# A change to a kernel

A Trainium2 kernel in Tile. Each change is traced through the code before it is run; then its result is given, and at the end why.

## The inputs

From the reference program:

~~~python
D_MODEL = 1024
BATCH = 1
SEQ = 1024
DEPTH = 1
CHUNK = 64
Q_BLOCK = 128
D_MIX = D_MODEL
SB_HEADS = 8
SB_HEAD_DIM = 64
DSA_HEADS = 8
DSA_HEAD_DIM = 64
DSA_KV_RANK = 128
IDX_HEADS = 8
IDX_DIM = 64
DSA_MAX_TOPK = 256
D_FF = 4 * D_MODEL
N_BUCKETS = 32
MAX_DISTANCE = 128
EPS = 1e-6
SB_QKV = 3 * SB_HEADS * SB_HEAD_DIM
DSA_Q = DSA_HEADS * DSA_KV_RANK
DSA_KV = DSA_KV_RANK
IDX_Q = IDX_HEADS * IDX_DIM
IDX_K = IDX_DIM
IDX_W = IDX_HEADS
D_IN_PROJ = SB_QKV + DSA_Q + DSA_KV + IDX_Q + IDX_K + IDX_W
SPLITS = [SB_QKV, SB_QKV + DSA_Q, SB_QKV + DSA_Q + DSA_KV,
          SB_QKV + DSA_Q + DSA_KV + IDX_Q, SB_QKV + DSA_Q + DSA_KV + IDX_Q + IDX_K]
kernel_name = "hybrid_stickbreak_dsa_adaln_trunk"
_drawn_inputs = setup_inputs
def setup_inputs(seed: int = 0) -> dict:
    key = jax.random.key(seed)
    ks = jax.random.split(key, 20)
    f32 = jnp.float32
    def nrm(k, shape, scale):
        return jax.random.normal(k, shape, f32) * scale
    def gain(k, shape):
        return 1.0 + 0.02 * jax.random.normal(k, shape, f32)
    return {
        "x": nrm(ks[0], (BATCH, SEQ, D_MODEL), 1.0),
        "c": nrm(ks[1], (BATCH, D_MODEL), 1.0),
        "w_mod": nrm(ks[2], (DEPTH, D_MODEL, 6 * D_MODEL), 0.5 * D_MODEL ** -0.5),
        "b_mod": nrm(ks[3], (DEPTH, 6 * D_MODEL), 0.02),
        "g_attn": gain(ks[4], (DEPTH, D_MODEL)),
        "w_in": nrm(ks[5], (DEPTH, D_MODEL, D_IN_PROJ), D_MODEL ** -0.5),
        "kv_norm_g": gain(ks[6], (DEPTH, DSA_KV_RANK)),
        "w_uv": nrm(ks[7], (DEPTH, DSA_HEADS, DSA_KV_RANK, DSA_HEAD_DIM), DSA_KV_RANK ** -0.5),
        "g_out_a": gain(ks[8], (DEPTH, SB_HEADS * SB_HEAD_DIM)),
        "g_out_b": gain(ks[9], (DEPTH, DSA_HEADS * DSA_HEAD_DIM)),
        "w_out": nrm(ks[10], (DEPTH, D_MIX, D_MODEL), D_MIX ** -0.5),
        "g_mlp": gain(ks[11], (DEPTH, D_MODEL)),
        "w_up": nrm(ks[12], (DEPTH, D_MODEL, D_FF), D_MODEL ** -0.5),
        "w_down": nrm(ks[13], (DEPTH, D_FF, D_MODEL), D_FF ** -0.5),
        "rel_bias": nrm(ks[14], (N_BUCKETS, DSA_HEADS), 0.2),
        "g_final": gain(ks[15], (D_MODEL,)),
    }
def setup_inputs(seed=0):
    import zlib
    import numpy as np
    out = dict(_drawn_inputs(seed))
    spreads = {}
    factors = {'g_attn': 5.461,
     'kv_norm_g': 8.0,
     'g_out_a': 8.0,
     'g_out_b': 8.0,
     'g_mlp': 6.756,
     'rel_bias': 5.292,
     'g_final': 2.839}
    for name, (base, spread) in spreads.items():
        noise = np.random.default_rng([zlib.crc32(name.encode()), seed]).standard_normal(out[name].shape)
        drawn = base * np.exp(spread * noise) if base else spread * noise
        out[name] = __import__('jax').numpy.asarray(drawn.astype(out[name].dtype))
    for name, factor in factors.items():
        out[name] = (out[name] * factor).astype(out[name].dtype)
    return out
~~~

## The kernel

This version passes the check below.

~~~python
from contextlib import ExitStack
import concourse.bass as bass
import concourse.tile as tile
from concourse import mybir
from concourse.masks import make_identity
from concourse._compat import with_exitstack
F32 = mybir.dt.float32
F32R = mybir.dt.float32r
BF16 = mybir.dt.bfloat16
I32 = mybir.dt.int32
AF = mybir.ActivationFunctionType
OP = mybir.AluOpType
PSUM = bass.MemoryType.PSUM
DRAM = bass.MemoryType.DRAM
P = 128
S = 1024
D = 1024
KT = 8
HD = 64
NB = 8
DFF = 4096
TOPK = 256
EPS = 1e-6
NEG = -1e30
LOW = -1e38
BIG = 3e38
C_Q, C_K, C_V, C_DQ, C_KV, C_IQ, C_IK = 0, 512, 1024, 1536, 2560, 2688, 3200
FFG = 4
DVE_BLOCKS, ACT_BLOCKS = (2, 3, 4, 5, 6), (7,)
TK0 = 2
OTB = 1
DEPTH = 1
TRB, AVB = 3, 1
DSL = 1
NBK = 0
PS_ACT, PS_POOL = (), (0, 1, 2, 3, 4, 5, 6)
MI = [2] * 8
MS = [0] * 2 + [1] * 30
DQ = [1] * 12 + [0] * 12 + [1, 0] * 4
TK = [1, 1, 2] * 10 + [1, 1]
DBG = {}
@with_exitstack
def tile_trunk(ctx: ExitStack, tc: tile.TileContext, x, w_mod, w_in, w_uv, w_out, w_up, w_down,
               rel_bias, onehot, cT, b_modT, b_mod, g_attnT, g_mlpT, g_oT, kv_gT, g_final, out):
    nc = tc.nc
    V, A, G, T, SY = nc.vector, nc.scalar, nc.gpsimd, nc.tensor, nc.sync
    def dbg(name, ap):
        if name in DBG:
            SY.dma_start(DBG[name], ap)
    cp = ctx.enter_context(tc.tile_pool(name="const", bufs=1))
    hp = ctx.enter_context(tc.tile_pool(name="hpool", bufs=32))
    wp = ctx.enter_context(tc.tile_pool(name="wpool", bufs=2))
    dp = ctx.enter_context(tc.tile_pool(name="dram", bufs=1, space=DRAM))
    c_sb = cp.tile([P, 8], F32, name="c_sb")
    A.dma_start(c_sb, cT)
    bmT = cp.tile([P, 48], F32, name="bmT")
    A.dma_start(bmT, b_modT)
    gaT = cp.tile([P, 8], F32, name="gaT")
    A.dma_start(gaT, g_attnT)
    ident = cp.tile([P, P], F32, name="ident")
    make_identity(nc, ident)
    identb = cp.tile([P, P], BF16, name="identb")
    V.tensor_copy(identb, ident)
    ones = cp.tile([P, 1], F32, name="ones")
    V.memset(ones, 1.0)
    mhalf = cp.tile([P, 1], F32, name="mhalf")
    V.memset(mhalf, -0.5)
    causal = cp.tile([P, P], BF16, name="causal")
    G.memset(causal, 0.0)
    G.affine_select(out=causal, in_=causal, compare_op=OP.is_gt, fill=NEG, base=0,
                    pattern=[[-1, P]], channel_multiplier=1)
    chunkm = cp.tile([P, P], BF16, name="chunkm")
    V.memset(chunkm, 0.0)
    V.memset(chunkm[0:64, 64:128], NEG)
    modT = cp.tile([P, 48], F32, name="modT")
    c_act = cp.tile([P, 8], F32, name="c_act")
    A.activation(c_act, c_sb, AF.Sigmoid)
    V.tensor_tensor(c_act, c_act, c_sb, op=OP.mult)
    def rstd(dst, ss, n):
        G.tensor_scalar(dst, ss, 1.0 / n, EPS, op0=OP.mult, op1=OP.add)
        G.tensor_tensor(dst, dst, mhalf[:, 0:1], op=OP.pow)
    def row_rstd(ps, cols, sqs, n, st):
        nt = sqs[0].shape[1] // P
        row_rstd1(cols, sqs, n, st)
        row_rstd2(ps, nt, st)
    def row_rstd1(cols, sqs, n, st):
        nt = sqs[0].shape[1] // P
        for j in range(nt):
            for t, sq in enumerate(sqs):
                T.matmul(cols[:, j:j + 1], sq[:, j * P:(j + 1) * P], ones[:, 0:1], start=t == 0, stop=t == len(sqs) - 1)
        V.tensor_scalar(st[:, 0:nt], cols[:, 0:nt], 1.0 / n, EPS, op0=OP.mult, op1=OP.add)
        G.tensor_tensor(st[:, 0:nt], st[:, 0:nt], mhalf[:, 0:1].to_broadcast([P, nt]), op=OP.pow)
    def row_rstd2(ps, nt, st):
        for j in range(nt):
            T.matmul(ps[:, j * P:(j + 1) * P], st[:, j:j + 1].to_broadcast([P, P]), ident, start=True, stop=True)
    def split(hi, lo, src, hi_eng=None, lo_eng=None):
        if hi_eng is V:
            V.tensor_copy(hi, src)
        else:
            A.activation(hi, src, AF.Copy)
        (lo_eng or V).tensor_tensor(lo, src, hi.bitcast(F32), op=OP.subtract)
    def load_split(shape, src, name, hi_tag=None, lo_tag=None, raw_tag=None, scale=None):
        hp_, ht, hb = hi_tag or (wp, "wh", 2)
        lp_, lt, lb = lo_tag or (wp, "wl", 2)
        rp_, rt, rb_ = raw_tag or (wp, "wr", 2)
        raw = rp_.tile(shape, F32, tag=rt, bufs=rb_, name=f"wr{name}")
        SY.dma_start(raw, src)
        hi = hp_.tile(shape, F32R, tag=ht, bufs=hb, name=f"wh{name}")
        lo = lp_.tile(shape, F32R, tag=lt, bufs=lb, name=f"wl{name}")
        if scale is not None:
            V.tensor_tensor(raw, raw, scale, op=OP.mult)
        A.activation(hi, raw, AF.Copy)
        G.tensor_tensor(lo, raw, hi.bitcast(F32), op=OP.subtract)
        return hi, lo
    def mm3(ps, ah, al, bh, bl, start, stop):
        T.matmul(ps, ah, bh, start=start, stop=False)
        T.matmul(ps, ah, bl, start=False, stop=False)
        T.matmul(ps, al, bh, start=False, stop=stop)
    scr = {n: dp.tile([P, S], F32, name=f"o_{n}") for n in range(8)}
    dqd = {h: dp.tile([P, S], F32, name=f"dq_{h}") for h in range(8)}
    biasd = dp.tile([8, 384], F32, name="biasd")
    x1d = dp.tile([S, D], F32, name="x1d")
    gate0d = dp.tile([1, D], F32, name="gate0d")
    hTh, hTl = {}, {}
    widths = {b: P * (b + 1) for b in range(NB)}
    with ExitStack() as pctx:
        bp = pctx.enter_context(tc.tile_pool(name="bpool", bufs=1))
        pp = pctx.enter_context(tc.tile_pool(name="psb", bufs=1, space=PSUM))
        def ztile(name):
            return pp.tile([P, S], F32, tag="z", bufs=2, name=name)
        def pjtile(name):
            return pp.tile([P, 512], F32, tag="tr", bufs=TRB, name=name)
        def trtile(name):
            return pp.tile([P, 512], F32, tag="tr", bufs=TRB, name=name)
        def avtile(name):
            return pp.tile([P, 512], F32, tag="av", bufs=AVB, name=name)
        def big(name, dt=F32):
            return bp.tile([P, S], dt, tag="wkL", bufs=4, name=name)
        def wktile(name, n):
            if n > 512:
                return big(name)
            return bp.tile([P, 512], F32, tag="wkS", bufs=4, name=name)
        def qktile(name):
            return bp.tile([P, S], F32R, tag="qk", bufs=6, name=name)
        def kltile(name):
            return bp.tile([P, S], F32R, tag="kl", bufs=2, name=name)
        def vtile(name):
            return bp.tile([P, 2, 4, P], F32R, tag="va", bufs=5, name=name)
        def zwin(n):
            if n <= 512:
                return 0, [(0, n)]
            return 512 - n // 2, [(0, n // 2), (n // 2, n)]
        wi = w_in.rearrange("(kt p) n -> p kt n", p=P)
        def wsplit(c0, name, m=P):
            return load_split([P, KT, m], wi[:, :, c0:c0 + m], name)
        def proj(ps, w, hf, m=P, c0=0, c1=512, kts=range(KT)):
            hi, lo = w
            for kt in kts:
                mm3(ps, hi[:, kt, :m], lo[:, kt, :m], hTh[kt, hf][:, c0:c1], hTl[kt, hf][:, c0:c1],
                    kt == 0, kt == KT - 1)
        xs = []
        for tt in range(8):
            xt = big(f"x{tt}") if tt < 4 else bp.tile([P, S], F32, tag="va", bufs=5, name=f"x{tt}")
            SY.dma_start(xt, x[tt * P:(tt + 1) * P, :])
            xs.append(xt)
        w_ik = wsplit(C_IK, "ik", 72)
        w_iq = wsplit(C_IQ, "iq0")
        wm = w_mod.rearrange("(kt p) n -> p kt n", p=P)
        raws = {}
        for kt in range(KT):
            for ct in (kt, 8 + kt):
                for u in range(2):
                    raws[ct, u] = hp.tile([P, 4, P], F32, tag="h", name=f"wm{ct}_{u}")
                    SY.dma_start(raws[ct, u], wm[:, 4 * u:4 * u + 4, ct * P:(ct + 1) * P])
        xnT = {}
        for hf in range(2):
            for t4 in range(4):
                tt = hf * 4 + t4
                xt = xs[tt]
                st = bp.tile([P, 2], F32, tag="st", bufs=4, name=f"xst{tt}")
                jk = bp.tile([P, D], mybir.dt.uint8, tag="jka", bufs=1, name=f"xjk{tt}")
                A.activation(jk, xt, AF.Square, accum_out=st[:, 0:1])
                rstd(st[:, 1:2], st[:, 0:1], D)
                V.tensor_scalar(xt, xt, st[:, 1:2], None, op0=OP.mult)
            for kt in range(KT):
                ps = trtile(f"xT{hf}_{kt}")
                for t4 in range(4):
                    T.transpose(ps[:, t4 * P:(t4 + 1) * P], xs[hf * 4 + t4][:, kt * P:(kt + 1) * P], ident)
                if hf == 0:
                    xnT[kt] = qktile(f"xnT{kt}") if kt < 6 else kltile(f"xnT{kt}")
                dst = xnT[kt].bitcast(F32)[:, hf * 512:(hf + 1) * 512]
                if kt % 2:
                    A.activation(dst, ps, AF.Copy)
                else:
                    V.tensor_copy(dst, ps)
        A1 = cp.tile([P, 8], F32, name="A1")
        ikps = ztile("ikps")
        iqps = ztile("iqps")
        for kt in range(KT):
            acc = bp.tile([P, 2, P], F32, tag="wt", bufs=2, name=f"macc{kt}")
            for s_, ct in ((1, 8 + kt), (0, kt)):
                for k in range(KT):
                    r = raws[ct, k // 4][:, k % 4, :]
                    if k == 0:
                        V.tensor_scalar(acc[:, s_, :], r, c_act[:, 0:1], None, op0=OP.mult)
                    else:
                        V.scalar_tensor_tensor(acc[:, s_, :], r, c_act[:, k:k + 1], acc[:, s_, :], op0=OP.mult, op1=OP.add)
            ps = trtile(f"pm{kt}")
            for s_ in range(2):
                T.matmul(ps[:, s_:s_ + 1], acc[:, s_, :], ones[:, 0:1], start=True, stop=True)
            V.tensor_tensor(modT[:, kt:kt + 1], ps[:, 0:1], bmT[:, kt:kt + 1], op=OP.add)
            V.tensor_tensor(modT[:, 8 + kt:9 + kt], ps[:, 1:2], bmT[:, 8 + kt:9 + kt], op=OP.add)
            V.scalar_tensor_tensor(A1[:, kt:kt + 1], modT[:, 8 + kt:9 + kt], 1.0, gaT[:, kt:kt + 1],
                                   op0=OP.add, op1=OP.mult)
            for hf in range(2):
                hTh[kt, hf] = hp.tile([P, 512], F32R, tag="h", name=f"hh{kt}_{hf}")
                hTl[kt, hf] = hp.tile([P, 512], F32R, tag="h", name=f"hl{kt}_{hf}")
                src = xnT[kt].bitcast(F32)[:, hf * 512:(hf + 1) * 512]
                A.activation(hTh[kt, hf], src, AF.Identity, bias=modT[:, kt:kt + 1], scale=A1[:, kt:kt + 1])
                A.activation(src, src, AF.Identity, bias=modT[:, kt:kt + 1], scale=A1[:, kt:kt + 1])
                G.tensor_tensor(hTl[kt, hf], src, hTh[kt, hf].bitcast(F32), op=OP.subtract)
            for hf in range(2):
                proj(ikps[:72, hf * 512:(hf + 1) * 512], w_ik, hf, 72, kts=(kt,))
            for hf, c0 in ((0, 256), (1, 0)):
                proj(iqps[:, hf * 512 + c0:(hf + 1) * 512], w_iq, hf, P, c0, 512, kts=(kt,))
        dbg("hTh0", hTh[0, 0].bitcast(F32))
        kvg = cp.tile([P, 1], F32, name="kvg")
        SY.dma_start(kvg, kv_gT)
        rb = cp.tile([32, 8], F32, name="rb")
        SY.dma_start(rb, rel_bias)
        ikd = qktile("ikd")
        ikl = kltile("ikl")
        iwT = big("iwT")
        for hf in range(2):
            cs = slice(hf * 512, hf * 512 + 512)
            ps = ikps[:, cs]
            A.activation(ikd[0:64, cs], ps[0:64], AF.Copy)
            A.activation(ikd[64:128, cs], ps[0:64], AF.Copy)
            A.activation(iwT[64:72, cs], ps[64:72], AF.Copy)
            V.tensor_tensor(ikl[0:64, cs], ps[0:64], ikd[0:64, cs].bitcast(F32), op=OP.subtract)
            V.tensor_tensor(ikl[64:128, cs], ps[0:64], ikd[0:64, cs].bitcast(F32), op=OP.subtract)
        iw = cp.tile([P, NB, 8], F32, name="iw")
        ps = avtile("iwps")
        for b in range(2, NB):
            T.transpose(ps[:, b * 8:b * 8 + 8], iwT[64:72, b * P:(b + 1) * P], ident[64:72, 64:72])
        V.tensor_scalar(iw[:, 2:, :], ps[:, 16:64].rearrange("p (b j) -> p b j", j=8), 8.0 ** -0.5, None, op0=OP.mult)
        sc24 = bp.tile([P, S], F32, name="sc24")
        sc = {2: sc24[:, 0:384], 4: sc24[:, 384:1024]}
        for b in (3, 5, 6, 7):
            sc[b] = bp.tile([P, widths[b]], F32, name=f"sc{b}")
        def stack_q(ps, cs, te, to):
            A.activation(te[0:64, cs], ps[0:64], AF.Copy)
            A.activation(to[64:128, cs], ps[64:128], AF.Copy)
            V.tensor_tensor(te[64:128, cs], ps[0:64], te[0:64, cs].bitcast(F32), op=OP.subtract)
            V.tensor_tensor(to[0:64, cs], ps[64:128], to[64:128, cs].bitcast(F32), op=OP.subtract)
        def qk2(z, qs, kd, kl, par, qc, n, mask=False):
            r = slice(64 * par, 64 * par + 64)
            off, parts = zwin(n)
            for c0, c1 in parts:
                dst = z[:, off + c0:off + c1]
                last = mask and c1 == n
                T.matmul(dst, qs[:, qc], kd[:, c0:c1], start=True, stop=False)
                T.matmul(dst, qs[r, qc], kl[r, c0:c1], start=False, stop=not last)
                if last:
                    T.matmul(z[:, off + n - P:off + n], identb, causal, start=False, stop=True)
            return z[:, off:off + n]
        def mod_piece(c, k2):
            c0 = 2048 + 512 * c
            if k2 == 0:
                macc2[c] = wktile(f"m2acc{c}", 512)
            acc = macc2[c]
            raw = bp.tile([P, 2, 512], F32, tag="va", bufs=5, name=f"m2raw{c}_{k2}")
            SY.dma_start(raw, wm[:, 2 * k2:2 * k2 + 2, c0:c0 + 512])
            for u in range(2):
                k = 2 * k2 + u
                if k == 0:
                    V.tensor_scalar(acc, raw[:, 0, :], c_act[:, 0:1], None, op0=OP.mult)
                else:
                    V.scalar_tensor_tensor(acc, raw[:, u, :], c_act[:, k:k + 1], acc, op0=OP.mult, op1=OP.add)
        def mod_finish(c):
            c0 = 2048 + 512 * c
            acc = macc2[c]
            ps = pjtile(f"m2ps{c}")
            if c < 2:
                row = wktile(f"m2row{c}", 512)[0:1, :]
                SY.dma_start(row, b_mod[None, c0:c0 + 512])
                T.matmul(ps[0:1, :], ones[:, 0:1], acc, start=True, stop=True)
                V.tensor_tensor(row, ps[0:1, :], row, op=OP.add)
                SY.dma_start(gate0d[:, c * 512:(c + 1) * 512], row)
            else:
                for j in range(4):
                    T.matmul(ps[:, j:j + 1], acc[:, j * P:(j + 1) * P], ones[:, 0:1], start=True, stop=True)
                t0 = 16 + 4 * c
                V.tensor_tensor(modT[:, t0:t0 + 4], ps[:, 0:4], bmT[:, t0:t0 + 4], op=OP.add)
        macc2 = {}
        mods = []
        for c in range(6):
            mods += [lambda c=c, k2=k2: mod_piece(c, k2) for k2 in range(4)] + [lambda c=c: mod_finish(c)]
        modi = iter(mods)
        def mod_some(n):
            for _ in range(n):
                s_ = next(modi, None)
                if s_:
                    s_()
        for t in range(4):
            te = qktile(f"iqe{t}")
            to = qktile(f"iqo{t}")
            w = wsplit(C_IQ + t * P, f"iq{t}") if t else None
            for hf, c0 in ((0, 256), (1, 0)):
                if t == 0:
                    ps = iqps[:, hf * 512:(hf + 1) * 512]
                else:
                    ps = pjtile(f"iq{t}_{hf}")
                    proj(ps[:, c0:512], w, hf, P, c0, 512)
                stack_q(ps[:, c0:512], slice(hf * 512 + c0, hf * 512 + 512), te, to)
            for par, qs in ((0, te), (1, to)):
                j = 2 * t + par
                for b in range(2, NB):
                    n = widths[b]
                    z = qk2(ztile(f"iz{j}_{b}"), qs, ikd, ikl, par, slice(b * P, (b + 1) * P), n)
                    r = wktile(f"ir{j}_{b}", n)
                    A.activation(r[:, :n], z, AF.Relu, scale=0.125)
                    if j == 0:
                        V.tensor_scalar(sc[b], r[:, :n], iw[:, b, 0:1], None, op0=OP.mult)
                    else:
                        V.scalar_tensor_tensor(sc[b], r[:, :n], iw[:, b, j:j + 1], sc[b], op0=OP.mult, op1=OP.add)
                mod_some(MI[j])
        for b in range(2, NB):
            V.memset(sc[b][0:64, widths[b] - 64:], LOW)
            dbg(f"sc{b}", sc[b])
        mk = {b: bp.tile([P, widths[b]], BF16, name=f"mk{b}") for b in range(2, NB)}
        where = {b: (0, j) for j, b in enumerate(DVE_BLOCKS)}
        where.update({b: (b, 0) for b in ACT_BLOCKS})
        thr, cnt, fb = {}, {}, {}
        for g in (0,) + ACT_BLOCKS:
            k = 1 if g else len(DVE_BLOCKS)
            thr[g] = cp.tile([P, k], I32, name=f"thr{g}")
            cnt[g] = cp.tile([P, k], F32, name=f"cnt{g}")
            fb[g] = cp.tile([P, k], I32, name=f"fb{g}")
            V.memset(thr[g], 0)
        def thr_of(b):
            g, j = where[b]
            return thr[g].bitcast(F32)[:, j:j + 1], cnt[g][:, j:j + 1]
        def count(b, op):
            t, c = thr_of(b)
            jk = bp.tile([P, S], mybir.dt.uint8, tag="jk", bufs=1, name=f"tk_jk{b}")
            V.tensor_scalar(jk[:, :widths[b]], sc[b], t, 0.5 - TOPK, op0=op, op1=OP.add, accum_out=c)
        def topk_step(i):
            for g in (0,) + ACT_BLOCKS:
                if g == 0:
                    for b in DVE_BLOCKS:
                        count(b, OP.is_ge)
                    V.tensor_scalar(fb[g], cnt[g].bitcast(I32), 31, i if i < 31 else 0, op1=OP.logical_shift_left,
                                    op0=OP.logical_shift_right if i < 31 else OP.arith_shift_right)
                    first = 1 << 30
                else:
                    jk = bp.tile([P, S], mybir.dt.uint8, tag="jka", bufs=1, name=f"tk_jka{g}")
                    A.activation(jk[:, :widths[g]], sc[g], AF.Sign, bias=thr[g].bitcast(F32), accum_out=cnt[g])
                    V.tensor_scalar(fb[g], cnt[g], 2 * TOPK - 1.5 - widths[g], 2.0 ** i if i < 31 else -1.0,
                                    op0=OP.is_lt, op1=OP.mult)
                    first = (1 << 30) | (-1 << 31)
                if i == 31:
                    V.tensor_scalar(thr[g], fb[g], 0, first, op0=OP.arith_shift_right, op1=OP.bitwise_xor)
                    continue
                V.scalar_tensor_tensor(thr[g], fb[g], (1 << i) >> 1, thr[g], op0=OP.bitwise_or, op1=OP.bitwise_xor)
        def topk_mask(b):
            n = widths[b]
            t, c = thr_of(b)
            eq = wktile(f"eq{b}", n)[:, :n]
            cs = wktile(f"cs{b}", n)[:, :n]
            if b in ACT_BLOCKS:
                V.tensor_scalar(t, t, -1.0, None, op0=OP.mult)
                nx = cp.tile([P, 2], F32, name=f"nx{b}")
                V.tensor_scalar(eq, sc[b], t, BIG, op0=OP.is_le, op1=OP.mult)
                V.tensor_tensor_reduce(cs, sc[b], eq, 1.0, BIG, OP.add, OP.min, nx[:, 0:1])
                jk = bp.tile([P, S], mybir.dt.uint8, tag="jk", bufs=1, name=f"tk_jn{b}")
                V.tensor_scalar(jk[:, :n], sc[b], nx[:, 0:1], 0.5 - TOPK, op0=OP.is_ge, op1=OP.add, accum_out=c)
                V.tensor_scalar(nx[:, 1:2], c, 0.0, None, op0=OP.is_gt)
                V.copy_predicated(t, nx[:, 1:2].bitcast(I32), nx[:, 0:1])
            count(b, OP.is_gt)
            V.tensor_scalar(c, c, -1.0, 0.5, op0=OP.mult, op1=OP.add)
            V.tensor_scalar(eq, sc[b], t, None, op0=OP.is_equal)
            V.tensor_tensor_scan(cs, eq, eq, 0.0, op0=OP.add, op1=OP.bypass)
            V.scalar_tensor_tensor(cs, cs, c, eq, op0=OP.is_le, op1=OP.mult)
            V.scalar_tensor_tensor(cs, sc[b], t, cs, op0=OP.is_gt, op1=OP.add)
            V.tensor_scalar(mk[b], cs, -1.0, -NEG, op0=OP.add, op1=OP.mult)
            dbg(f"mk{b}", mk[b])
        va = {}
        def v_split(vt, ps):
            pv = ps.rearrange("p (u h d) -> p u h d", u=2, h=4)
            A.activation(vt[:, :, :, 0:64], pv, AF.Copy)
            V.tensor_tensor(vt[:, :, :, 64:128], pv, vt[:, :, :, 0:64].bitcast(F32), op=OP.subtract)
        def v_group(g):
            c0 = C_V + g * 256
            ws = [load_split([P, 4, 256], wi[:, 4 * k2:4 * k2 + 4, c0:c0 + 256], f"v{g}_{k2}") for k2 in range(2)]
            for t2 in range(4):
                vt = vtile(f"va{g}_{t2}")
                ps = pjtile(f"v{g}_{t2}")
                for u in range(2):
                    tt = 2 * t2 + u
                    hf, t0 = tt // 4, (tt % 4) * P
                    for kt in range(KT):
                        hi, lo = ws[kt // 4]
                        mm3(ps[:, u * 256:(u + 1) * 256], hTh[kt, hf][:, t0:t0 + P], hTl[kt, hf][:, t0:t0 + P],
                            hi[:, kt % 4, :], lo[:, kt % 4, :], kt == 0, kt == KT - 1)
                v_split(vt, ps)
                va[g, t2] = vt
        def av_pair(i, w0, w1, vs, hh, ot, par, nm):
            ps = avtile(f"av{nm}_{i}")
            nk = 2 * i + 2
            for k0 in range(0, nk, 2):
                tr = trtile(f"tr{nm}_{i}_{k0}")
                last = k0 + 1 == nk - 1
                for u in range(2):
                    kt = k0 + u
                    half = last and u == 1
                    if not half:
                        T.transpose(tr[:, u * 256:u * 256 + P], w0[:, kt * P:(kt + 1) * P], ident)
                    o = u * 256 + (0 if half else P)
                    T.transpose(tr[:, o:o + P], w1[:, kt * P:(kt + 1) * P], ident)
                n = 384 if last else 512
                wt = bp.tile([P, 2, 512], F32R, tag="wt", bufs=2, name=f"wt{nm}_{i}_{k0}")
                A.activation(wt[:, 0, :n], tr[:, :n], AF.Copy)
                V.tensor_tensor(wt[:, 1, :n], tr[:, :n], wt[:, 0, :n].bitcast(F32), op=OP.subtract)
                for u in range(2):
                    kt = k0 + u
                    half = last and u == 1
                    dst = ps[:, P:256] if half else ps[:, 0:256]
                    vv = vs[kt // 2][:, kt % 2, hh, :]
                    for l in range(2):
                        rhs = wt[:, l, 256:384] if half else wt[:, l, u * 256:(u + 1) * 256]
                        T.matmul(dst, vv, rhs, start=kt == 0 and l == 0, stop=half and l == 1)
            tmp = bp.tile([64, 256], F32, tag="ot2", bufs=2, name=f"tm{nm}_{i}")
            A.activation(tmp, ps[64:128, 0:256], AF.Copy)
            V.tensor_tensor(ot[64 * par:64 * par + 64, i * 256:(i + 1) * 256], ps[0:64, 0:256], tmp, op=OP.add)
        def sb_project(pr):
            r = {}
            def start_q():
                r["w"] = wsplit(C_Q + pr * P, f"q{pr}")
                r["qe"], r["qo"] = qktile(f"qe{pr}"), qktile(f"qo{pr}")
            def half_q(hf):
                ps = pjtile(f"q{pr}_{hf}")
                proj(ps, r["w"], hf)
                stack_q(ps, slice(hf * 512, hf * 512 + 512), r["qe"], r["qo"])
            def start_k():
                r["w"] = wsplit(C_K + pr * P, f"k{pr}")
                r["ke"], r["ko"], r["kl"] = qktile(f"ke{pr}"), qktile(f"ko{pr}"), kltile(f"kl{pr}")
            def half_k(hf):
                ke, ko, kl = r["ke"], r["ko"], r["kl"]
                cs = slice(hf * 512, hf * 512 + 512)
                ps = pjtile(f"k{pr}_{hf}")
                proj(ps, r["w"], hf)
                for p0 in (0, 64):
                    A.activation(ke[p0:p0 + 64, cs], ps[0:64], AF.Copy)
                    A.activation(ko[p0:p0 + 64, cs], ps[64:128], AF.Copy)
                V.tensor_tensor(kl[0:64, cs], ps[0:64], ke[0:64, cs].bitcast(F32), op=OP.subtract)
                V.tensor_tensor(kl[64:128, cs], ps[64:128], ko[64:128, cs].bitcast(F32), op=OP.subtract)
            steps = [lambda: (start_q(), half_q(0)), lambda: half_q(1), None, None,
                     lambda: (start_k(), half_k(0)), lambda: half_k(1)]
            return r, steps
        def sb_weights(h, i, r):
            par = h % 2
            q, k = (r["qo"], r["ko"]) if par else (r["qe"], r["ke"])
            ws = []
            for b in (2 * i, 2 * i + 1):
                n = widths[b]
                z = qk2(ztile(f"sz{h}_{b}"), q, k, r["kl"], par, slice(b * P, (b + 1) * P), n, True)
                be = wktile(f"be{h}_{b}", n)
                m = wktile(f"m{h}_{b}", n)
                A.activation(m[:, :n], z, AF.Sigmoid, scale=-0.125)
                A.activation(be[:, :n], z, AF.Sigmoid, scale=0.125)
                V.tensor_tensor_scan(m[:, :n][:, ::-1], m[:, :n][:, ::-1], m[:, :n][:, ::-1], 1.0,
                                     op0=OP.mult, op1=OP.bypass)
                G.tensor_tensor(be[:, :n - 1], be[:, :n - 1], m[:, 1:n], op=OP.mult)
                ws.append(be)
            return ws
        kv = {}
        def kv_start():
            kv["w"] = wsplit(C_KV, "kv")
            kv["h"] = bp.tile([P, S], F32R, tag="sc24", name="kvh")
            kv["l"] = bp.tile([P, S], F32R, tag="sc7", name="kvl")
        def kv_half(hf):
            cs = slice(hf * 512, hf * 512 + 512)
            ps = pjtile(f"kv{hf}")
            proj(ps, kv["w"], hf)
            sq = wktile(f"kvsq{hf}", 512)
            kf = wktile(f"kvf{hf}", 512)
            A.activation(sq, ps, AF.Square)
            A.activation(kf, ps, AF.Copy)
            st = bp.tile([P, 4], F32, tag="st", bufs=4, name=f"kvst{hf}")
            rs = pjtile(f"kvrs{hf}")
            row_rstd(rs, avtile(f"kvss{hf}"), [sq], P, st)
            V.scalar_tensor_tensor(kf, kf, kvg[:, 0:1], rs, op0=OP.mult, op1=OP.mult)
            split(kv["h"][:, cs], kv["l"][:, cs], kf, A, G)
        def bias_table():
            oh = wktile("oh", 512)
            SY.dma_start(oh[0:32, 0:384], onehot)
            ps = avtile("bias")
            T.matmul(ps[0:8, 0:384], rb, oh[0:32, 0:384], start=True, stop=True)
            fb8 = wktile("fb8", 512)
            V.tensor_copy(fb8[0:8, 0:384], ps[0:8, 0:384])
            SY.dma_start(biasd, fb8[0:8, 0:384])
        vb = {}
        def vb_group(g):
            hi, lo = load_split([P, 4, 64], w_uv[4 * g:4 * g + 4].rearrange("h r d -> r h d"), f"u{g}")
            hi2, lo2 = hi.rearrange("p h d -> p (h d)"), lo.rearrange("p h d -> p (h d)")
            for t2 in range(4):
                vt = vtile(f"vb{g}_{t2}")
                ps = pjtile(f"vb{g}_{t2}")
                for u in range(2):
                    cs = slice((2 * t2 + u) * P, (2 * t2 + u + 1) * P)
                    mm3(ps[:, u * 256:(u + 1) * 256], kv["h"][:, cs], kv["l"][:, cs], hi2, lo2, True, True)
                v_split(vt, ps)
                vb[g, t2] = vt
        nbs = {}
        dqw = {}
        def dq_half(h, hf):
            if hf == 0:
                dqw[h] = wsplit(C_DQ + h * P, f"dq{h}")
            ps = pjtile(f"dq{h}_{hf}")
            proj(ps, dqw[h], hf)
            f = wktile(f"dqf{h}_{hf}", 512)
            A.activation(f, ps, AF.Copy, scale=P ** -0.5)
            SY.dma_start(dqd[h][:, hf * 512:(hf + 1) * 512], f)
        def ds_load(h):
            r = {}
            r["ql"] = qktile(f"dql{h}")
            raw = bp.tile([P, S], F32, tag="qk", bufs=6, name=f"dqr{h}")
            SY.dma_start(raw, dqd[h])
            r["qh"] = qktile(f"dqh{h}")
            split(r["qh"], r["ql"], raw, A, G)
            if h % 2 == 0:
                nb = bp.tile([P, 2, 256], F32, tag="sc6" if h % 4 else "sc5", name=f"nb{h}")
                src = bass.AP(tensor=biasd.tensor, offset=biasd[h:h + 1, 0:1].offset, ap=[[1, P], [384, 2], [1, 256]])
                SY.dma_start(nb, src)
                nbs[h], nbs[h + 1] = nb[:, 0, ::-1], nb[:, 1, ::-1]
            r["nb"] = nbs[h]
            return r
        def ds_weights(h, i, r):
            qh, ql, nb = r["qh"], r["ql"], r["nb"]
            ws = []
            for u in range(2):
                b = 2 * i + u
                n = widths[b]
                zt = ztile(f"dz{h}_{b}")
                qc = slice(b * P, (b + 1) * P)
                off, parts = zwin(n)
                nn = min(n, 256)
                nf = n - nn
                for c0, c1 in parts:
                    last = c1 == n
                    mm3(zt[:, off + c0:off + c1], qh[:, qc], ql[:, qc], kv["h"][:, c0:c1], kv["l"][:, c0:c1], True, not last)
                    if last and b < 2:
                        T.matmul(zt[:, off + n - P:off + n], identb, chunkm, start=False, stop=True)
                    elif last:
                        T.matmul(zt[:, off + nf:off + n], identb, mk[b][:, nf:], start=False, stop=True)
                z = zt[:, off:off + n]
                st = bp.tile([P, 4], F32, tag="st", bufs=4, name=f"dst{h}_{b}")
                l = wktile(f"dl{h}_{b}", n)[:, :n]
                V.tensor_tensor_reduce(l[:, nf:], z[:, nf:], nb[:, 256 - nn:], -1.0, 3e38, OP.add, OP.min, st[:, 0:1])
                mx = st[:, 0:1]
                if nf:
                    V.tensor_tensor_reduce(l[:, :nf], z[:, :nf], mk[b][:, :nf], -1.0, mx, OP.add, OP.min, st[:, 1:2])
                    mx = st[:, 1:2]
                A.activation(l, l, AF.Exp, bias=mx, scale=-1.0, accum_out=st[:, 2:3])
                V.reciprocal(st[:, 3:4], st[:, 2:3])
                if b in PS_ACT:
                    A.activation(l, l, AF.Copy, scale=st[:, 3:4])
                elif b in PS_POOL:
                    G.tensor_tensor(l, l, st[:, 3:4].to_broadcast([P, n]), op=OP.mult)
                else:
                    V.tensor_scalar(l, l, st[:, 3:4], None, op0=OP.mult)
                ws.append(l)
            return ws
        def ds_finish(h, i, ws):
            ot = ots[4 + h // 2]
            av_pair(i, ws[0], ws[1], [vb[h // 4, t] for t in range(4)], h % 4, ot, h % 2, f"d{h}")
            if h % 2 and h < 7 and i == order[-1]:
                SY.dma_start(scr[4 + h // 2], ot)
                dbg(f"ob{h // 2}", ot)
        order = (3, 1, 2, 0)
        r, steps = sb_project(0)
        v_group(0)
        for s_ in steps:
            if s_:
                s_()
        tk = iter([lambda i=i: topk_step(i) for i in range(31, -1, -1)] + [lambda b=b: topk_mask(b) for b in range(2, NB)])
        def topk_some(n):
            for _ in range(n):
                s_ = next(tk, None)
                if s_:
                    s_()
        topk_some(TK0)
        dqi = iter(range(16))
        bias_table()
        cur = {0: r}
        ots = {}
        pending = None
        def sb_finish(h, i, ws):
            av_pair(i, ws[0], ws[1], [va[h // 4, t] for t in range(4)], h % 4, ots[h // 2], h % 2, f"s{h}")
            if h % 2 and i == order[-1]:
                SY.dma_start(scr[h // 2], ots[h // 2])
                dbg(f"oa{h // 2}", ots[h // 2])
        for pr in range(4):
            cur[pr + 1], steps = sb_project(pr + 1) if pr < 3 else (None, [None] * 6)
            ots[pr] = bp.tile([P, S], F32, tag="ot", bufs=OTB, name=f"ota{pr}")
            k = 0
            for h in (2 * pr, 2 * pr + 1):
                for i in order:
                    ws = sb_weights(h, i, cur[pr])
                    if pending:
                        sb_finish(*pending)
                    pending = (h, i, ws)
                    if pr == 2 and k == 0:
                        v_group(1)
                    topk_some(TK[8 * pr + k])
                    mod_some(MS[8 * pr + k])
                    if k < 6 and steps[k]:
                        steps[k]()
                    for _ in range(DQ[8 * pr + k]):
                        n_ = next(dqi)
                        dq_half(n_ // 2, n_ % 2)
                    if pr == 3 and k in (2, 4):
                        if k == 2:
                            kv_start()
                        kv_half(k // 4)
                    k += 1
        sb_finish(*pending)
        topk_some(99)
        mod_some(99)
        oh_, ol_ = {}, {}
        def htile(name, dt=F32R):
            return hp.tile([P, 512], dt, tag="h", name=name)
        def norm_cols(cols, sqs, n):
            for j in range(n):
                for t, sq in enumerate(sqs):
                    T.matmul(cols[:, j:j + 1], sq[:, j * P:(j + 1) * P], ones[:, 0:1], start=t == 0, stop=t == len(sqs) - 1)
        of_ = {}
        def load_o(kt, hf):
            of_[kt, hf] = htile(f"of{kt}_{hf}", F32)
            SY.dma_start(of_[kt, hf], scr[kt][:, hf * 512:(hf + 1) * 512])
        na = {}
        def norm_a_sum(hf, kt):
            load_o(kt, hf)
            sq = htile(f"sqa{kt}_{hf}", F32)
            A.activation(sq, of_[kt, hf], AF.Square)
            if kt:
                G.tensor_tensor(na[hf], na[hf], sq, op=OP.add)
            else:
                na[hf] = sq
        def norm_a_rstd(hf):
            st = bp.tile([P, 4], F32, tag="nst", bufs=2, name=f"nst{hf}")
            row_rstd1(pjtile(f"ssa{hf}"), [na[hf]], 512, st)
            na[hf] = st
        def norm_a_scale(hf):
            rs = pjtile(f"rsa{hf}")
            row_rstd2(rs, 4, na[hf])
            for kt in range(4):
                raw = of_[kt, hf]
                V.scalar_tensor_tensor(raw, raw, goT[:, kt:kt + 1], rs, op0=OP.mult, op1=OP.mult)
        def norm_a_split(hf, kt):
            oh_[kt, hf], ol_[kt, hf] = htile(f"oh{kt}_{hf}"), htile(f"ol{kt}_{hf}")
            split(oh_[kt, hf], ol_[kt, hf], of_[kt, hf], A, G)
        sqb = {}
        def part_b(kt, hf):
            load_o(kt, hf)
            sq = htile(f"sqb{kt}_{hf}", F32)
            A.activation(sq, of_[kt, hf], AF.Square)
            if hf in sqb:
                G.tensor_tensor(sqb[hf], sqb[hf], sq, op=OP.add)
            else:
                sqb[hf] = sq
        def norm_b(i):
            hf, c0 = i // 2, (i % 2) * 256
            ts = slice(c0, c0 + 256)
            sq = bp.tile([P, 256], F32, tag="ot2", bufs=2, name=f"sq7_{i}")
            o7 = ots[7][:, i * 256:(i + 1) * 256]
            A.activation(sq, o7, AF.Square)
            rs = pjtile(f"rsb{i}")
            st = bp.tile([P, 4], F32, tag="st", bufs=4, name=f"nstb{i}")
            row_rstd(rs[:, 0:256], rs[:, 508:512], [sqb[hf][:, ts], sq], 512, st)
            for kt in range(4, 8):
                raw = o7 if kt == 7 else of_[kt, hf][:, ts]
                V.scalar_tensor_tensor(raw, raw, goT[:, kt:kt + 1], rs[:, 0:256], op0=OP.mult, op1=OP.mult)
                if (kt, hf) not in oh_:
                    oh_[kt, hf], ol_[kt, hf] = htile(f"oh{kt}_{hf}"), htile(f"ol{kt}_{hf}")
                split(oh_[kt, hf][:, ts], ol_[kt, hf][:, ts], raw, A, G)
        wo = {}
        def wo_load(kt):
            va_, qk_ = (bp, "va", 5), (bp, "qk", 6)
            hi_tag = {0: (wp, "wh", 2), 7: (bp, "sc24", 1)}.get(kt, qk_ if kt < 4 else va_)
            lo_tag = {0: (wp, "wl", 2), 6: (bp, "wt", 2), 7: (bp, "sc7", 1)}.get(kt, qk_ if kt < 4 else va_)
            wo[kt] = load_split([P, D], w_out[kt * P:(kt + 1) * P, :], f"o{kt}", hi_tag, lo_tag, (bp, "kl", 2), gate0)
        h2h, h2l = {}, {}
        def out_tile(tt):
            hf, c0 = tt // 4, (tt % 4) * P
            z = ztile(f"wo{tt}")
            xt = big(f"xr{tt}")
            SY.dma_start(xt, x[tt * P:(tt + 1) * P, :])
            for kt in range(KT):
                hi, lo = wo[kt]
                for ch in range(2):
                    cs = slice(ch * 512, ch * 512 + 512)
                    mm3(z[:, cs], oh_[kt, hf][:, c0:c0 + P], ol_[kt, hf][:, c0:c0 + P], hi[:, cs], lo[:, cs],
                        kt == 0, kt == KT - 1)
            V.tensor_tensor(xt, z, xt, op=OP.add)
            SY.dma_start(x1d[tt * P:(tt + 1) * P, :], xt)
            dbg(f"x1_{tt}", xt)
            st = bp.tile([P, 4], F32, tag="st", bufs=4, name=f"h2st{tt}")
            jk = bp.tile([P, D], mybir.dt.uint8, tag="jka", bufs=1, name=f"x1jk{tt}")
            A.activation(jk, xt, AF.Square, accum_out=st[:, 0:1])
            rstd(st[:, 1:2], st[:, 0:1], D)
            V.tensor_scalar(xt, xt, st[:, 1:2], None, op0=OP.mult)
            return xt
        def h2_pair(i, xs):
            hf, c0 = i // 2, (i % 2) * 256
            ts = slice(c0, c0 + 256)
            for k2 in range(4):
                ps = trtile(f"x2T{i}_{k2}")
                full = wktile(f"h2f{i}_{k2}", 512)
                for u in range(2):
                    kt = 2 * k2 + u
                    for t in range(2):
                        T.transpose(ps[:, u * 256 + t * P:u * 256 + (t + 1) * P], xs[t][:, kt * P:(kt + 1) * P], ident)
                for u in range(2):
                    kt = 2 * k2 + u
                    if (kt, hf) not in h2h:
                        h2h[kt, hf], h2l[kt, hf] = htile(f"h2h{kt}_{hf}"), htile(f"h2l{kt}_{hf}")
                    f = full[:, u * 256:(u + 1) * 256]
                    A.activation(f, ps[:, u * 256:(u + 1) * 256], AF.Identity, bias=modT[:, 24 + kt:25 + kt],
                                 scale=A2[:, kt:kt + 1])
                    split(h2h[kt, hf][:, ts], h2l[kt, hf][:, ts], f, V, G if u else V)
        vb_group(0)
        r = ds_load(0)
        gmT = cp.tile([P, 8], F32, name="gmT")
        SY.dma_start(gmT, g_mlpT)
        goT = cp.tile([P, 8], F32, name="goT")
        SY.dma_start(goT, g_oT)
        A2 = cp.tile([P, 8], F32, name="A2")
        V.scalar_tensor_tensor(A2, modT[:, 32:40], 1.0, gmT, op0=OP.add, op1=OP.mult)
        gate0 = kltile("gate0").bitcast(F32)
        SY.dma_start(gate0, gate0d.to_broadcast([P, D]))
        pending = []
        def ds_done(h, i, ws):
            ds_finish(h, i, ws)
            if h == 7:
                norm_b(i)
        extra = {}
        def at(h, k, f, *a):
            extra.setdefault((h, k), []).append((f, a))
        for hf in range(2):
            h0 = 1 + 2 * hf
            for kt in range(4):
                at(h0, kt, norm_a_sum, hf, kt)
            at(h0 + 1, 0, norm_a_rstd, hf)
            at(h0 + 1, 1, norm_a_scale, hf)
            for kt in range(4):
                at(h0 + 1 + (kt > 1), (2 + kt) % 4, norm_a_split, hf, kt)
        for h, kt in ((3, 4), (5, 5), (7, 6)):
            for k in range(2):
                at(h, k + NBK, part_b, kt, 1 - k)
        at(6, 1, wo_load, 0)
        at(6, 2, wo_load, 1)
        at(7, 0, wo_load, 2)
        for h in range(8):
            nxt = None
            if h % 2 == 0:
                ots[4 + h // 2] = bp.tile([P, S], F32, tag="ot", bufs=OTB, name=f"otb{h}")
            for k, i in enumerate(order if h < 7 else (3, 2, 1, 0)):
                pending.append((h, i, ds_weights(h, i, r)))
                if len(pending) > DEPTH:
                    ds_done(*pending.pop(0))
                if k == DSL and h < 7:
                    nxt = ds_load(h + 1)
                if h == 4 and k == 0:
                    vb_group(1)
                for f, a in extra.get((h, k), ()):
                    f(*a)
            r = nxt
        for p_ in pending:
            ds_done(*p_)
        for kt in range(3, 8):
            wo_load(kt)
        prev = None
        for i in (3, 2, 1, 0):
            xs = [out_tile(2 * i), out_tile(2 * i + 1)]
            if prev:
                h2_pair(*prev)
            prev = (i, xs)
        h2_pair(*prev)
    with ExitStack() as pctx:
        gp = pctx.enter_context(tc.tile_pool(name="gpool", bufs=1, reuse_waits="tile"))
        pp = pctx.enter_context(tc.tile_pool(name="psc", bufs=1, space=PSUM, reuse_waits="tile"))
        def ptile(name):
            return pp.tile([P, 512], F32, tag="p1", bufs=4, name=name)
        x1 = {}
        bmg = gp.tile([1, D], F32, tag="sq", bufs=2, name="bmg")
        SY.dma_start(bmg, b_mod[None, 5 * D:6 * D])
        gate3 = gp.tile([P, D], F32, tag="gate", bufs=1, name="gate3")
        ones_pp = ones[:, 0:1].to_broadcast([P, P])
        for ch in range(2):
            c0 = 5 * D + ch * 512
            acc = gp.tile([P, D], F32, tag="x1l", bufs=1, name=f"gacc{ch}")[:, 0:512]
            for k2 in range(4):
                raw = gp.tile([P, 2, 512], F32, tag="wr", bufs=2, name=f"graw{ch}_{k2}")
                SY.dma_start(raw, wm[:, 2 * k2:2 * k2 + 2, c0:c0 + 512])
                for u in range(2):
                    k = 2 * k2 + u
                    if k == 0:
                        V.tensor_scalar(acc, raw[:, 0, :], c_act[:, 0:1], None, op0=OP.mult)
                    else:
                        V.scalar_tensor_tensor(acc, raw[:, u, :], c_act[:, k:k + 1], acc, op0=OP.mult, op1=OP.add)
            V.tensor_tensor(acc[0:1, :], acc[0:1, :], bmg[0:1, ch * 512:(ch + 1) * 512], op=OP.add)
            ps = ptile(f"gps{ch}")
            T.matmul(ps, ones_pp, acc, start=True, stop=True)
            A.activation(gate3[:, ch * 512:(ch + 1) * 512], ps, AF.Copy)
        wu = w_up.rearrange("(kt p) n -> p kt n", p=P)
        gfin = gp.tile([P, D], F32, tag="gate", bufs=1, name="gfin")
        SY.dma_start(gfin, g_final[None, :].to_broadcast([P, D]))
        NG = DFF // P // FFG
        for fg in range(NG):
            uh, ul, wdh, wdl = {}, {}, {}, {}
            for f in range(FFG):
                ft = fg * FFG + f
                wuh, wul = load_split([P, KT, P], wu[:, :, ft * P:(ft + 1) * P], f"up{ft}")
                uh[f] = gp.tile([P, S], F32R, tag="g4", bufs=16, name=f"uh{ft}")
                ul[f] = gp.tile([P, S], F32R, tag="g4", bufs=16, name=f"ul{ft}")
                for hf in (1, 0):
                    cs = slice(hf * 512, hf * 512 + 512)
                    ps = ptile(f"up{ft}_{hf}")
                    for kt in range(KT):
                        mm3(ps, wuh[:, kt, :], wul[:, kt, :], h2h[kt, hf], h2l[kt, hf], kt == 0, kt == KT - 1)
                    r = gp.tile([P, 512], F32, tag="sq", bufs=2, name=f"r{ft}_{hf}")
                    A.activation(r, ps, AF.Relu)
                    V.scalar_tensor_tensor(r, ps, 0.0, r, op0=OP.max, op1=OP.mult)
                    split(uh[f][:, cs], ul[f][:, cs], r)
                wdh[f], wdl[f] = load_split([P, D], w_down[ft * P:(ft + 1) * P, :], f"d{ft}",
                                            (gp, "g4", 16), (gp, "g4", 16), (gp, "wr", 2), gate3)
            for tt in (4, 5, 6, 7, 0, 1, 2, 3):
                if fg == 0:
                    x1[tt] = gp.tile([P, D], F32, tag="x1l" if tt == 3 else f"x1_{tt}", bufs=1, name=f"x1_{tt}")
                    SY.dma_start(x1[tt], x1d[tt * P:(tt + 1) * P, :])
                for ch in range(2):
                    cs = slice(ch * 512, ch * 512 + 512)
                    ps = pp.tile([P, 512], F32, tag="p2", bufs=4, name=f"dn{fg}_{tt}_{ch}")
                    for f in range(FFG):
                        c0 = tt * P
                        mm3(ps, uh[f][:, c0:c0 + P], ul[f][:, c0:c0 + P], wdh[f][:, cs], wdl[f][:, cs],
                            f == 0, f == FFG - 1)
                    V.tensor_tensor(x1[tt][:, cs], ps, x1[tt][:, cs], op=OP.add)
                if fg == NG - 1:
                    st = gp.tile([P, 2], F32, tag="st2", bufs=4, name=f"fst{tt}")
                    y = gp.tile([P, D], F32, tag="wr", bufs=2, name=f"y{tt}")
                    A.activation(y, x1[tt], AF.Square, accum_out=st[:, 0:1])
                    rstd(st[:, 1:2], st[:, 0:1], D)
                    V.scalar_tensor_tensor(y, x1[tt], st[:, 1:2], gfin, op0=OP.mult, op1=OP.mult)
                    SY.dma_start(out[tt * P:(tt + 1) * P, :], y)
def _onehot():
    import math
    import numpy as np
    rel = 127 - np.arange(384, dtype=np.int64)
    n = np.abs(rel)
    nf = np.maximum(n, 8).astype(np.float32)
    large = 8 + (np.log(nf / np.float32(8)) / np.float32(math.log(16.0)) * np.float32(8)).astype(np.int32)
    bucket = np.where(rel > 0, 16, 0) + np.where(n < 8, n, np.minimum(large, 15))
    m = (np.arange(32)[:, None] == bucket[None, :]).astype(np.float32)
    m[15] -= 1.0
    return m
def _layouts(i):
    import numpy as np
    cols = lambda a: np.asarray(a).reshape(-1, 128).T
    return {
        "x": np.asarray(i["x"])[0], "w_mod": np.asarray(i["w_mod"])[0], "w_in": np.asarray(i["w_in"])[0],
        "w_uv": np.asarray(i["w_uv"])[0], "w_out": np.asarray(i["w_out"])[0], "w_up": np.asarray(i["w_up"])[0],
        "w_down": np.asarray(i["w_down"])[0], "rel_bias": np.asarray(i["rel_bias"]), "onehot": _onehot(),
        "cT": cols(i["c"]), "b_modT": cols(i["b_mod"]), "b_mod": np.asarray(i["b_mod"])[0],
        "g_attnT": cols(i["g_attn"]), "g_mlpT": cols(i["g_mlp"]),
        "g_oT": np.concatenate([cols(i["g_out_a"]), cols(i["g_out_b"])], axis=1),
        "kv_gT": cols(i["kv_norm_g"]), "g_final": np.asarray(i["g_final"]),
    }
def kernel(**inputs):
    import numpy as _np
    import concourse.bacc as _bacc
    import concourse.tile as _tile
    from concourse import mybir as _mybir
    from concourse.bass_utils import run_bass_kernel_spmd as _run
    nc = _bacc.Bacc("TRN2", target_bir_lowering=False, num_devices=1)
    arrays, args = {}, {}
    for name, a in _layouts(inputs).items():
        a = _np.ascontiguousarray(a)
        arrays[f"in_{name}_dram"] = a
        args[name] = nc.dram_tensor(f"in_{name}_dram", a.shape, _mybir.dt.from_np(a.dtype), kind="ExternalInput").ap()
    o = nc.dram_tensor("out_0_dram", (S, D), _mybir.dt.float32, kind="ExternalOutput").ap()
    with _tile.TileContext(nc, schedule_with_timeline_sim=True) as tc:
        tile_trunk(tc, out=o, **args)
    r = _run(nc, [arrays], core_ids=[0])
    return r.results[0]["out_0_dram"].reshape(1, S, D)
~~~

## The check

Each version is built for the chip and then run in the instruction-level simulator with its race detector on. The run must end, and the outputs must be finite and agree with the reference within bounds. A version can fail by a data race, a semaphore race, a deadlock, NaN or inf, wrong values, a read of memory that it has not written, or a refusal by the build. The simulator fills memory that was never written with NaN and refuses most reads of bytes that still belong to an earlier tile. Tile gives a tile its slot at its first write; tiles of one tag take their slots in the order in which the code first writes them, while other ready work may be reordered; a deadlock over slots is found when the kernel is built. The race detector takes semaphore waits and drains, with what follows from them, as order. Queue order serves between TensorE's matmuls and transposes, except in the row-tile case below; on another engine it does not order a compute instruction's write after an earlier compute instruction's read, whatever the distance. It also counts as data races, when nothing orders them, two engines on one PSUM bank and 32-partition quadrant, reads included; two matmuls from different row tiles of one tiling mode into one bank and quadrant; and two Pool instructions in which different Q7 cores both read or both write the same 16 partitions, the cores being counted from each operand's start partition. A wait on an engine's compute instruction covers its earlier compute instructions. Most reads of SBUF or PSUM bytes last written under another tensor's name are refused, padding included.

## Change 1, to the kernel above

~~~diff
--- before.py
+++ after.py
@@ -798,7 +798,7 @@
         SY.dma_start(bmg, b_mod[None, 5 * D:6 * D])
         gate3 = gp.tile([P, D], F32, tag="gate", bufs=1, name="gate3")
         ones_pp = ones[:, 0:1].to_broadcast([P, P])
-        for ch in range(2):
+        def gate_half(ch):
             c0 = 5 * D + ch * 512
             acc = gp.tile([P, D], F32, tag="x1l", bufs=1, name=f"gacc{ch}")[:, 0:512]
             for k2 in range(4):
@@ -834,8 +834,12 @@
                     A.activation(r, ps, AF.Relu)
                     V.scalar_tensor_tensor(r, ps, 0.0, r, op0=OP.max, op1=OP.mult)
                     split(uh[f][:, cs], ul[f][:, cs], r)
-                wdh[f], wdl[f] = load_split([P, D], w_down[ft * P:(ft + 1) * P, :], f"d{ft}",
-                                            (gp, "g4", 16), (gp, "g4", 16), (gp, "wr", 2), gate3)
+                if fg == 0 and f < 2:
+                    gate_half(f)
+                for f2 in {(0, 0): (), (0, 1): (0, 1)}.get((fg, f), (f,)):
+                    fd = fg * FFG + f2
+                    wdh[f2], wdl[f2] = load_split([P, D], w_down[fd * P:(fd + 1) * P, :], f"d{fd}",
+                                                  (gp, "g4", 16), (gp, "g4", 16), (gp, "wr", 2), gate3)
             for tt in (4, 5, 6, 7, 0, 1, 2, 3):
                 if fg == 0:
                     x1[tt] = gp.tile([P, D], F32, tag="x1l" if tt == 3 else f"x1_{tt}", bufs=1, name=f"x1_{tt}")
~~~

### Trace

1. The diff, hunk by hunk.
- Hunk 1: `for ch in range(2):` becomes `def gate_half(ch):`. The body (tags "x1l", "wr" of `gp`, "p1"; writes to `gate3`, reads of `bmg` under tag "sq") no longer runs ahead of the `gfin` load.
- Hunk 2: `gate_half(f)` is called at fg = 0, f = 0 and 1, after the up-projection of that f. The `w_down` loads (tags "g4", "wr", scale `gate3`) are regrouped by a dictionary on (fg, f).

2. New code order, by hand.
- Before the loop: `bmg` load, `gate3 = gp.tile(..., tag="gate", bufs=1)` with no write, then `SY.dma_start(gfin, ...)`.
- (0,0): up0, `gate_half(0)` writes `gate3[:, 0:512]`, no down load.
- (0,1): up1, `gate_half(1)` writes `gate3[:, 512:1024]`, then fd = 0 and 1.
- (0,2): fd = 2. Middle trip (3,1): default `(f,)`, fd = 13. Last trip (7,3): fd = 31.
All 32 row blocks of `w_down` are loaded once, and `wdh[0..3]` exist before the `tt` loop.

3. Is `gate3` complete before its first read? The read is `V.tensor_tensor(raw, raw, scale, op=OP.mult)` in `load_split` for fd = 0. It comes after `gate_half(1)` in code order, so both `A.activation(gate3[:, ch * 512:(ch + 1) * 512], ps, AF.Copy)` precede it. The data order holds.

4. Tag "gate" has one slot, and two tiles: `gate3` and `gfin = gp.tile([P, D], F32, tag="gate", bufs=1, name="gfin")`. Tile gives a slot at the first write, and tiles of one tag are first written in code order. In the passing version `gate3` was written first; `gfin`'s DMA came second and waited for the last reader of `gate3`, the scale of fd = 31. After the change, which is written first? `SY.dma_start(gfin, g_final[None, :].to_broadcast([P, D]))` stands before `for fg in range(NG)`, and the first write of `gate3` is now inside trip (0,0). `gfin` takes the only slot.

5. When is `gfin` released? Its readers are `V.scalar_tensor_tensor(y, x1[tt], st[:, 1:2], gfin, ...)` under `if fg == NG - 1`, NG = 4096 // 128 // 4 = 8, so fg = 7. The chain backward:
- that instruction reads `x1[tt]`, which has summed `dn0_tt_ch` to `dn7_tt_ch`;
- `dn0_*` reads `wdh[0]`, `wdl[0]`;
- these come from `raw` scaled by `gate3`;
- the write of `gate3` needs the "gate" slot, held by `gfin` until those readers finish.
The chain is a cycle made of data dependences and one slot. No reordering of ready work breaks it.

6. Tag "sq", two slots. `bmg` holds one until `V.tensor_tensor(acc[0:1, :], acc[0:1, :], bmg[...])` in `gate_half(1)`. Meanwhile `r0_1`, `r0_0`, `r1_1`, `r1_0` are written. Does this block? Each `r` is finished by `split(uh[f][:, cs], ul[f][:, cs], r)`, which needs nothing from the gate; with the other slot taken from the free pool they run one after another. How slots are picked is not in the printed lines. At worst this is a second slot cycle, the same kind of failure.

7. Tag "x1l", one slot: `gacc0`, `gacc1`, then `x1[3]` at fg = 0. `gacc0` is released by `T.matmul(ps, ones_pp, acc, ...)`, which needs only a "p1" slot. `gacc1` is released in the same way and the code order of first writes is unchanged, so this tag adds no cycle.

8. Tag "p1", four banks: up0_1, up0_0, gps0, up1_1, up1_0, gps1, and so on. `gps0` stays held because its reader is the blocked `gate3` copy, and `gps1` likewise. This is a consequence of step 5, not a separate fault. PSUM stays at 4 + 4 banks.

9. Tag "wr" of `gp`: eight `graw` tiles, then `wrd0`, `wrd1`; each `graw` is freed by its two `c_act` multiplies. Tag "g4": uh0, ul0, uh1, ul1, then four down tiles, 16 per group against `bufs=16`. Shapes, engines and operands are those of the moved lines, and no tag grows.

10. Weighing. Indices, coverage and space check out in steps 2, 3, 7 and 9. The fault of steps 4 and 5 is certain on every schedule: `gfin` owns the single "gate" slot until the end, and the end depends on `gate3`. The question over "sq" in step 6 is only possible and ranks below it. Nothing runs before the schedule is formed, so no race or value fault is met earlier. The forecast is a deadlock over slots, found when the kernel is built.

Verdict before the run: it deadlocks (chance of passing: 4 in 100).

### Result

The version deadlocked.

~~~text
DeadlockException: Deadlock detected!
Tile gate3_8486 (needed by I-8577, InstActivation from kernel.py::816) is waiting for a slot of tag 'gate' of pool 'gpool' (bufs=1); all of that tag's slots are held by gfin_8487.
Tile wrd2_8749 (needed by I-8750, InstDMACopy from kernel.py::107) is waiting for a slot of tag 'wr' of pool 'gpool' (bufs=2); all of that tag's slots are held by wrd0_8667, wrd1_8674.
Tile r3_1_8789 (needed by I-8790, InstActivation from kernel.py::834) is waiting for a slot of tag 'sq' of pool 'gpool' (bufs=2); all of that tag's slots are held by r2_0_8744, r2_1_8714.
Tile up4_1_9079 (needed by I-9080, InstMatmult from kernel.py::116) is waiting for a slot of tag 'p1' of pool 'psc' (bufs=4); all of that tag's slots are held by gps0_8575, gps1_8664, up3_0_8794, up3_1_8764.
Tile whup6_9223 (needed by I-9225, InstActivation from kernel.py::112) is waiting for a slot of tag 'wh' of pool 'wpool' (bufs=2); all of that tag's slots are held by whup4_9073, whup5_9148.
Tile wrup8_9595 (needed by I-9596, InstDMACopy from kernel.py::107) is waiting for a slot of tag 'wr' of pool 'wpool' (bufs=2); all of that tag's slots are held by wrup6_9221, wrup7_9296.
If the tiles on a line above must be live at the same time, raise bufs= for their tag or give some of them another tag.
  line 898, in kernel: with _tile.TileContext(nc, schedule_with_timeline_sim=True) as tc:
~~~

## Trying a fix

Steps 4 and 5 found it: gate3_8486, wanted by I-8577 at line 816, waits for the one 'gate' slot, held by gfin_8487. The lines on 'wr', 'sq', 'p1' and 'wh' show work backed up behind it. The gfin load must follow the gate3 writes in code order.

~~~diff
--- before.py
+++ after.py
@@ -816,6 +816,4 @@
             A.activation(gate3[:, ch * 512:(ch + 1) * 512], ps, AF.Copy)
         wu = w_up.rearrange("(kt p) n -> p kt n", p=P)
-        gfin = gp.tile([P, D], F32, tag="gate", bufs=1, name="gfin")
-        SY.dma_start(gfin, g_final[None, :].to_broadcast([P, D]))
         NG = DFF // P // FFG
         for fg in range(NG):
@@ -841,4 +839,7 @@
                     wdh[f2], wdl[f2] = load_split([P, D], w_down[fd * P:(fd + 1) * P, :], f"d{fd}",
                                                   (gp, "g4", 16), (gp, "g4", 16), (gp, "wr", 2), gate3)
+            if fg == NG - 1:
+                gfin = gp.tile([P, D], F32, tag="gate", bufs=1, name="gfin")
+                SY.dma_start(gfin, g_final[None, :].to_broadcast([P, D]))
             for tt in (4, 5, 6, 7, 0, 1, 2, 3):
                 if fg == 0:
~~~

gate3 now takes the slot first, and gfin follows fd = 31, its last scale read, yet precedes every y. No buffer grows. The remaining risk is a hidden cycle in 'sq', 'g4' or 'p1'; bmg needs only the graw, gacc0 and gps0 work to be freed, and the message already shows r2 tiles in both 'sq' slots. A group writes 16 'g4' tiles for 16 slots, so a pass is likely. Chance of passing: 91 in 100.

The patched version passed the check.

The run confirms that the schedule forms and the values hold; the patched version was not run on a chip. It cures the fault and keeps `gate_half` inside the first trip. "must follow the gate3 writes" is too strict: the first write suffices. "needs only the graw, gacc0 and gps0 work" leaves out `gacc1`.

## Why change 1 failed

The check's description of Tile gives the rule: a slot is given at the first write, and tiles of one tag are first written in code order. Before the change the `for ch in range(2)` loop wrote `gate3` ahead of `SY.dma_start(gfin, ...)`, so with `bufs=1` the `gfin` load simply waited for the last reader of `gate3`.

On a chip. The build stops while the instructions are being ordered, so no program exists and nothing reaches a chip.

The trace in hindsight. The forecast of a deadlock was right; steps 4 and 5 hold and decide it. The doubt in step 6, over how slots are picked, is settled for this case: the message shows "sq" held by two r2 tiles, so `bmg` had been released, and the patched version keeps the same "sq" lines and passes. Step 8 is confirmed by gps0_8575 and gps1_8664 among the holders of "p1".

To carry over. When a change moves the first write of a tile later in the code, list the other tiles of its tag and check which is now written first. With `bufs=1`, and if both tiles keep the same tag, a tile whose readers depend on the moved tile must have its first write later in the code than the moved tile's first write; Tile then makes it wait for that tile's last use, as the original kernel did with `gfin`.
